# A change to a kernel

A Trainium2 kernel in Tile. Each change is traced through the code before it is run; then its result is given, and at the end why.

## The inputs

From the reference program:

~~~python
D_MODEL = 2048
BATCH = 1
SEQ = 1024
DEPTH = 1
D_MIX = D_MODEL
D_GMLP = D_MIX // 2
D_LRU = D_MIX - D_GMLP
CHUNK = 128
GMLP_HEAD_DIM = 128
N_GMLP_HEADS = D_GMLP // GMLP_HEAD_DIM
LRU_BLOCK = 128
N_LRU_BLOCKS = D_LRU // LRU_BLOCK
CONV_WIDTH = 4
LRU_C = 8.0
D_PLE = 256
EPS = 1e-6
D_IN_PROJ = 3 * D_GMLP + 2 * D_LRU
kernel_name = "hymba_gmlp_rglru_sandwich_ple"
_first_inputs = setup_inputs
_narrow_inputs = setup_inputs
~~~

The reference program's inputs, by name, type and shape:

~~~text
x: float32 [1, 1024, 2048]
p: float32 [1, 1, 1024, 256]
pre_g: float32 [1, 2048]
w_in: float32 [1, 2048, 5120]
gmlp_ln_g: float32 [1, 1024]
gmlp_ln_b: float32 [1, 1024]
gmlp_ws: float32 [1, 8, 128, 128]
gmlp_bs: float32 [1, 8, 128]
conv_w: float32 [1, 4, 1, 1024]
conv_b: float32 [1, 1024]
w_a: float32 [1, 8, 128, 128]
b_a: float32 [1, 8, 128]
w_x: float32 [1, 8, 128, 128]
b_x: float32 [1, 8, 128]
lam: float32 [1, 1024]
gmlp_out_g: float32 [1, 1024]
lru_out_g: float32 [1, 1024]
w_out: float32 [1, 2048, 2048]
post_g: float32 [1, 2048]
w_pe: float32 [1, 256, 2048]
w_pg: float32 [1, 2048, 2048]
~~~

## The kernel

This version passes the check below.

~~~python
from contextlib import ExitStack
import concourse.bass as bass
import concourse.tile as tile
from concourse import mybir
from concourse.masks import make_identity
from concourse._compat import with_exitstack
F32 = mybir.dt.float32
F32R = mybir.dt.float32r
AF = mybir.ActivationFunctionType
ALU = mybir.AluOpType
P = 128
T = 1024
D = 2048
TH = 512
NH = 8
NC = 4
EPS = 1e-6
N_RAW = 5
N_HL = 3
N_ACT = 32
N_LD = 4
N_H = 8
_COLS = [("pre_g", 16), ("ln_g", 8), ("ln_b", 8), ("conv_w", 32), ("conv_b", 8), ("b_a", 8),
         ("b_x", 8), ("lam", 8), ("gmlp_out_g", 8), ("lru_out_g", 8), ("post_g", 16)]
_OFF = {}
_n = 0
for _name, _w in _COLS:
    _OFF[_name] = _n
    _n += _w
NCOL = _n
TWOS = (2, 2, 2, 2)
ONES = (1,) * 8
SET1 = (2, 2, 2, 1, 1)
W_AHEAD = 2
A_AHEAD = 3
@with_exitstack
def block_kernel(ctx: ExitStack, tc: tile.TileContext, xq, pT, w_v, w_l1, w_l2, w_u1, w_u2, w_o4, w_o1, w_o2, w_g4, w_g1,
                 w_g2, w_e, wsT, w_ax, cols, bs, outq):
    nc = tc.nc
    cpool = ctx.enter_context(tc.tile_pool(name="const", bufs=1))
    pool = ctx.enter_context(tc.tile_pool(name="work", bufs=1))
    zp = ctx.enter_context(tc.tile_pool(name="zp", bufs=8, space=bass.MemoryType.PSUM))
    dpool = ctx.enter_context(tc.tile_pool(name="spill", bufs=1, space=bass.MemoryType.DRAM))
    HALF = [slice(0, TH), slice(TH, T)]
    load, store = nc.sync, nc.scalar
    def dram(name, *shape):
        return dpool.tile(list(shape), F32, name=name)
    def quarters(name):
        return [[dram(f"{name}{q}_{c}", P, 2, TH) for c in range(NC)] for q in range(4)]
    xn_d, y_d, yn_d, o_d, h_d = (quarters(n) for n in ("xn", "y", "yn", "o", "h"))
    m_d = [[dram(f"m{h}_{j}", P, TH) for j in range(2)] for h in range(NH)]
    def parts(name, n, names):
        return [{k: dram(f"{name}{u}_{k}", P, TH) for k in names} for u in range(n)]
    cv = cpool.tile([P, NCOL], F32, name="cv")
    ones_r = cpool.tile([P, P], F32R, name="ones_r")
    ones = ones_r.bitcast(F32)
    ident = cpool.tile([P, P], F32, name="ident")
    def col(name, i):
        o = _OFF[name] + i
        return cv[:, o:o + 1]
    def t_raw():
        return pool.tile([P, T], F32, tag="raw", bufs=N_RAW, name="w_raw")
    def t_act(name, dtype=F32, shape=(P, 2, TH)):
        return pool.tile(list(shape), dtype, tag="act", bufs=N_ACT, name=name)
    def t_ld(name, shape=(P, 2, TH), dtype=F32):
        return pool.tile(list(shape), dtype, tag="ld", bufs=N_LD, name=name)
    def t_h(name):
        return pool.tile([P, TH], F32, tag="h", bufs=N_H, name=name)
    def psum(name="z"):
        return zp.tile([P, TH], F32, tag="z", name=name)
    def sub(out, a, b, engine=None):
        (engine or nc.vector).tensor_tensor(out=out, in0=a, in1=b, op=ALU.subtract)
    def add(out, a, b, engine=None):
        (engine or nc.vector).tensor_tensor(out=out, in0=a, in1=b, op=ALU.add)
    def mul(out, a, b, engine=None):
        (engine or nc.vector).tensor_tensor(out=out, in0=a, in1=b, op=ALU.mult)
    def copy(out, src):
        nc.scalar.activation(out=out, in_=src, func=AF.Copy)
    def split(hi, lo, src):
        copy(hi, src)
        sub(lo, src, hi.bitcast(F32))
    def rsqrt_small(dst, src, n):
        s = cpool.tile([P, n], F32, tag=f"rs_s{n}", bufs=2, name="rs_s")
        nc.scalar.activation(out=s, in_=src, func=AF.Sqrt)
        nc.vector.reciprocal(out=dst, in_=s)
        mul(s, dst, dst)
        mul(s, s, src)
        nc.vector.tensor_scalar(out=s, in0=s, scalar1=-0.5, scalar2=1.5, op0=ALU.mult, op1=ALU.add)
        mul(dst, dst, s)
    def rms_small(accs, n, dst):
        m = dst.shape[1]
        ps = psum("g")
        for j in range(m):
            for i, acc in enumerate(accs):
                nc.tensor.matmul(ps[:, j:j + 1], lhsT=acc[:, j * P:(j + 1) * P], rhs=ones[:, 0:1],
                                 start=i == 0, stop=i == len(accs) - 1)
        v = cpool.tile([P, m], F32, tag=f"rms_v{m}", bufs=2, name="rms_v")
        nc.vector.tensor_scalar(out=v, in0=ps[:, 0:m], scalar1=1.0 / n, scalar2=EPS,
                                op0=ALU.mult, op1=ALU.add)
        rsqrt_small(dst, v, m)
    def spread(src, dst):
        hi = cpool.tile([P, 4], F32R, tag="sp_hi", bufs=2, name="sp_hi")
        lo = cpool.tile([P, 4], F32R, tag="sp_lo", bufs=2, name="sp_lo")
        split(hi, lo, src)
        dgs = []
        for r in (hi, lo):
            dgs.append(pool.tile([P, 4, P], F32R, tag="h", bufs=N_H, name="diag"))
            nc.vector.tensor_tensor(out=dgs[-1], in0=ident.unsqueeze(1).broadcast_to([P, 4, P]),
                                    in1=r.bitcast(F32).unsqueeze(2).broadcast_to([P, 4, P]), op=ALU.mult)
        yield 1
        ps = psum("g")
        for i, dg in enumerate(dgs):
            nc.tensor.matmul(ps, lhsT=ones_r, rhs=dg.rearrange("p a b -> p (a b)"),
                             start=i == 0, stop=i == 1)
        copy(dst, ps)
    def add_sq(acc, src, first, tmp=None):
        if first:
            nc.scalar.activation(out=acc, in_=src, func=AF.Square)
        else:
            tmp = t_h("sq") if tmp is None else tmp
            nc.scalar.activation(out=tmp, in_=src, func=AF.Square)
            add(acc, acc, tmp)
    smalls = {}
    def norm(accs, n, s, j, wait):
        yield wait
        for acc in accs[1:]:
            add(accs[0], accs[0], acc)
        hi, lo = (pool.tile([P, TH], F32R, tag="h", bufs=N_H, name="sq" + k) for k in "hl")
        split(hi, lo, accs[0])
        yield 1
        ps, v, r, dst = psum("g"), t_h("var"), t_h("std"), pool.tile([P, TH], F32, tag="s", bufs=4, name="s")
        for i, a in enumerate((hi, lo)):
            nc.tensor.matmul(ps, lhsT=ones_r, rhs=a, start=i == 0, stop=i == 1)
        nc.vector.tensor_scalar(out=v, in0=ps, scalar1=1.0 / n, scalar2=EPS, op0=ALU.mult, op1=ALU.add)
        nc.scalar.activation(out=r, in_=v, func=AF.Sqrt)
        if j:
            yield 1
        nc.vector.reciprocal(out=dst, in_=r)
        mul(r, dst, dst)
        mul(r, r, v)
        nc.vector.tensor_scalar(out=r, in0=r, scalar1=-0.5, scalar2=1.5, op0=ALU.mult, op1=ALU.add)
        mul(dst, dst, r)
        s[j] = dst
    def norm_x(accs, n, s, j, wait):
        yield wait
        small = cpool.tile([P, 4], F32, tag="small", bufs=4, name="small")
        smalls[j] = small
        rms_small(accs, n, small)
        yield 1
        dst = pool.tile([P, TH], F32, tag="s", bufs=4, name="s")
        yield from spread(small, dst)
        s[j] = dst
    marks, steps, tasks, early = [], [], [], {}
    def load_late(out, src):
        ins = load.dma_start(out=out, in_=src)
        if marks:
            tc.add_manual_dep(ins.ins, marks[-1].ins.name,
                              mybir.DependencyInfo(mybir.DependencyClass.Sync, mybir.DependencyReason.DATA),
                              reason="load_late")
    def spawn(task):
        wait(task, [0, task])
    def wait(task, entry):
        n = next(task, None)
        if n is not None:
            entry[0] = n
            tasks.append(entry)
    def tick():
        for entry in tasks[:]:
            entry[0] -= 1
            if entry[0] <= 0 and entry in tasks:
                tasks.remove(entry)
                wait(entry[1], entry)
    def has(d, j):
        while j not in d:
            assert tasks, j
            print("forced", j, len(marks))
            tick()
        return d[j]
    class Step:
        def __init__(self, load, prep, mm, post=None, acts=()):
            self.load, self.prep, self.mm, self.post, self.acts = load, prep, mm, post, list(acts)
            self.raws, self.hl, self.lead = None, None, A_AHEAD
            steps.append(self)
    def prepare(m):
        for f in steps[m].acts:
            f()
        steps[m].acts = ()
    def issue():
        n = 0
        while n < len(steps):
            for m in range(n, min(n + W_AHEAD + 2, len(steps))):
                if steps[m].raws is None:
                    steps[m].raws = steps[m].load()
                if steps[m].hl is None and m <= n + W_AHEAD:
                    steps[m].hl = steps[m].prep(*steps[m].raws)
                if n == 0:
                    prepare(m)
            tick()
            for m in range(n, min(n + A_AHEAD + 1, len(steps))):
                if m - n <= steps[m].lead:
                    prepare(m)
            for f in early.get(n, ()):
                f()
            steps[n].mm(steps[n].hl)
            steps[n].hl = None
            if steps[n].post is not None:
                steps[n].post()
            n += 1
        while tasks:
            tick()
    def weights(src, start=False):
        raw = t_raw()
        if start:
            for c in HALF:
                load.dma_start(out=raw[:, c], in_=src[:, c])
        else:
            load.dma_start(out=raw, in_=src)
        return raw
    def heads(raw, start=False):
        hl = pool.tile([P, 2, T], F32R, tag="hl", bufs=N_HL, name="w_hl")
        for c in HALF if start else (slice(0, T),):
            split(hl[:, 0, c], hl[:, 1, c], raw[:, c])
        return hl
    class Acts:
        def __init__(self, name, fetch, t_d=None, made_t=False):
            self.fetch, self.made, self.made_t = fetch, {}, made_t
            self.t1_d, self.t2_d = t_d or [[dram(f"{name}t{n}_{c}", P, 2, TH) for c in range(NC)] for n in (1, 2)]
        def put(self, v, c, src):
            a = t_act("a" + v + "h", F32R), t_act("a" + v + "l", F32R)
            split(a[0], a[1], src)
            self.made[v, c] = a
        def again(self, d, c):
            t = t_ld("t")
            load_late(t, d[c])
            return t
        def make(self, v, c):
            if (v, c) in self.made:
                return
            if v in ("11", "21"):
                self.put(v, c, self.fetch({"11": 0, "21": 2}[v], c))
            elif v in ("T1", "T2") and self.made_t:
                self.put(v, c, self.again(self.t2_d if v == "T2" else self.t1_d, c))
            elif v in ("T1", "T2"):
                x11, x12 = self.fetch(0, c), self.fetch(1, c)
                sub(x11, x12, x11)
                x22 = self.fetch(3, c)
                t2 = t_ld("t2")
                sub(t2, x22, x11)
                store.dma_start(out=self.t2_d[c], in_=t2)
                self.put("T2", c, t2)
                store.dma_start(out=self.t1_d[c], in_=x11)
                self.put("T1", c, x11)
            elif v in ("T3", "22"):
                x12, x22 = self.fetch(1, c), self.fetch(3, c)
                sub(x12, x22, x12)
                self.put("T3", c, x12)
                self.put("22", c, x22)
            else:
                x21, t2 = self.fetch(2, c), self.again(self.t2_d, c)
                sub(x21, x21, t2)
                self.put("T4", c, x21)
        def calls(self, v, cs):
            return [lambda v=v, c=c: self.make(v, c) for c in cs]
    class Acts3(Acts):
        def make(self, v, c):
            if (v, c) in self.made:
                return
            if v in ("T1", "T2"):
                x11, x12 = self.fetch(0, c), self.fetch(1, c)
                sub(x12, x12, x11)
                self.put("T1", c, x12)
                x22 = self.fetch(3, c)
                sub(x22, x22, x12)
                store.dma_start(out=self.t2_d[c], in_=x22)
                self.put("T2", c, x22)
            elif v == "T4":
                x21, t2 = self.fetch(2, c), self.again(self.t2_d, c)
                sub(x21, x21, t2)
                self.put("T4", c, x21)
            else:
                Acts.make(self, v, c)
    class Group:
        def __init__(self, w, n, acts):
            self.w, self.n, self.acts = w, n, acts
            self.raws, self.s_d = {}, None
        def step(self, get, v, j, qs, prep, fresh=True, post=None):
            m = 8 // self.n
            def mm(hl):
                pss = get()
                for i in range(m):
                    kp = j * m + i
                    a = [x[:, kp % 2] for x in self.acts.made[v, kp // 2]]
                    for n, (w, x) in enumerate(((0, 0), (1, 0), (0, 1))):
                        for u, ps in enumerate(pss):
                            o = (i * self.n + u) * P
                            ins = nc.tensor.matmul(ps, lhsT=hl[:, w, o:o + P], rhs=a[x],
                                                   start=fresh and kp == 0 and n == 0,
                                                   stop=kp == 7 and n == 2, skip_group_check=True)
                            if (i, n, u) == (0, 0, 0):
                                marks.append(ins)
            def loads():
                return [weights(self.s_d[j] if q == "s" else self.w[j, q]) for q in qs]
            return Step(loads, prep, mm, (lambda: [f() for f in post]) if post else None,
                        self.acts.calls(v, range(j * m // 2, (j * m + m + 1) // 2)))
        def bank(self):
            pss = []
            def get():
                if not pss:
                    pss.extend(psum() for _ in range(self.n))
                return pss
            return get
        def each(self, f, get, last):
            return [lambda u=u: f(u, get()[u]) for u in range(self.n)] if last else []
        def set1a(self, p1):
            tiles, end = range(self.n), self.n - 1
            self.pa = self.bank()
            for j in tiles:
                self.step(self.pa, "11", j, (0,), heads, True,
                          self.each(p1, self.pa, j == end))
        def set1b(self, p2):
            tiles, end = range(self.n), self.n - 1
            pb = self.bank()
            for j in tiles:
                self.step(pb, "21", j, (1,), heads, True, self.each(p2, pb, j == end))
        def set1c(self, u2):
            tiles, end = range(self.n), self.n - 1
            def prep(a21, a22, a11, j):
                add(a21, a21, a22)
                sub(a22, a21, a11)
                if self.s_d is None:
                    self.raws["s1", j] = a21
                else:
                    store.dma_start(out=self.s_d[j], in_=a21)
                return heads(a22)
            for j in tiles:
                self.step(self.pa, "T2", j, (2, 3, 0), lambda *a, j=j: prep(*a, j), False, self.each(u2, self.pa, j == end))
        def set1d(self, u4):
            tiles, end = range(self.n), self.n - 1
            for j in tiles:
                self.step(self.pa, "T1", j, ("s",) if self.s_d else (),
                          lambda *s1, j=j: heads(*s1 or (self.raws.pop(("s1", j)),)), False,
                          self.each(u4, self.pa, j == end))
        def alone_6(self, p6):
            pb, end = self.bank(), self.n - 1
            def prep(a21, a22, a11, j):
                add(a21, a21, a22)
                sub(a22, a21, a11)
                self.raws["s1", j] = a21
                return heads(a22)
            for j in range(self.n):
                self.step(pb, "T2", j, (2, 3, 0), lambda *a, j=j: prep(*a, j), True, self.each(p6, pb, j == end))
        def alone_5(self, p5):
            pb, end = self.bank(), self.n - 1
            for j in range(self.n):
                self.step(pb, "T1", j, (), lambda j=j: heads(self.raws.pop(("s1", j))), True,
                          self.each(p5, pb, j == end))
        def set2_7(self, p7):
            self.pa = self.bank()
            def prep(a11, a21):
                sub(a11, a11, a21)
                self.raws["s3"] = a11
                return heads(a11)
            self.step(self.pa, "T3", 0, (0, 2), prep, True, self.each(p7, self.pa, True))
        def s4(self, a12):
            add(a12, a12, self.raws.pop("s3"))
            return a12
        def set2_4(self, p74, late, hold=False):
            def prep(a22=None, a12=None):
                if late:
                    return heads(self.raws.pop("22"))
                hl = heads(a22)
                t = self.raws["s4"] = t_act("s4", shape=(P, T)) if hold else a12
                sub(t, a12, a22)
                if hold:
                    spawn(summed())
                return hl
            def summed():
                yield 1
                self.s4(self.raws["s4"])
            self.step(self.pa, "T4", 0, () if late else (3, 1), prep, False, self.each(p74, self.pa, True))
        def set2_3(self, p3, late, hold=False):
            pb = self.bank()
            def prep(a12=None, a22=None):
                if late:
                    self.raws["22"] = a22
                    sub(a12, a12, a22)
                else:
                    a12 = self.raws.pop("s4")
                return heads(a12 if hold else self.s4(a12))
            self.step(pb, "22", 0, (1, 3) if late else (), prep, True, self.each(p3, pb, True))
    def groups(w, sizes, acts):
        at = 0
        for n in sizes:
            yield at, Group(w[at:at + n], n, acts)
            at += n
    sums = [0]
    def sum_places(n):
        sums[0] += 1
        return [dram(f"s{sums[0]}_{j}", P, T) for j in range(n)]
    def set1(w, at, sizes, acts, make, lead=2, early_half=False):
        both = []
        for n in sizes:
            both.append((Group(w[at:at + n], n, acts), make(at, n)))
            at += n
        more = list(both)
        def one(k):
            for g, f in more[:1]:
                if k:
                    g.set1b(f.p2)
                    more.pop(0)
                else:
                    g.set1a(f.p1)
        for k in (0, 1) * lead:
            one(k)
        for g, f in both[:-2]:
            g.set1c(f.u2)
            one(0)
            g.set1d(f.u4)
            one(1)
        for g, f in both[-2:]:
            if early_half:
                g.s_d = sum_places(g.n)
            g.set1c(f.u2)
        for g, f in both[-2:]:
            g.set1d(f.u4)
    def ahead(at, calls):
        for i, f in enumerate(calls):
            early.setdefault(at[i * len(at) // len(calls)], []).append(f)
    class First1:
        def __init__(self, d, at, done):
            self.d, self.at, self.done, self.t = d, at, done, {}
        def p1(self, u, ps):
            self.t[u] = t_h("c11")
            copy(self.t[u], ps)
        def p2(self, u, ps):
            t = self.t[u]
            add(t, t, ps)
            self.done(self.at + u, t)
        def put(self, k, u, ps):
            t = t_h(k)
            copy(t, ps)
            store.dma_start(out=self.d[self.at + u][k], in_=t)
        def u2(self, u, ps):
            self.put("u2", u, ps)
        def u4(self, u, ps):
            self.put("u4", u, ps)
    class Units:
        def __init__(self, name, w4, w1, w2, acts, done, held=()):
            self.d = parts(name, NH, ("p1", "u2", "u4"))
            self.w4, self.w1, self.w2 = w4, w1, w2
            self.acts, self.done, self.held, self.t = acts, done, held, {}
        def set_a(self):
            for n in (0, 4):
                g = Group(self.w4[n:n + 4], 4, self.acts)
                g.set1b(lambda u, ps, n=n: self.p2(n + u, ps))
                g.set1a(lambda u, ps, n=n: self.p1(n + u, ps))
        def p2(self, u, ps):
            self.t[u] = t_h("c11")
            copy(self.t[u], ps)
        def p1(self, u, ps):
            p1, t = t_h("p1"), self.t.pop(u)
            copy(p1, ps)
            store.dma_start(out=self.d[u]["p1"], in_=p1)
            add(t, t, ps)
            self.done(u, 0, t)
        def set_b(self):
            for at, m in [(0, 2)] + [(u, 1) for u in range(2, NH)]:
                g = Group((self.w1 if m == 2 else self.w2)[at:at + m], m, self.acts)
                n = len(steps)
                g.alone_6(lambda u, ps, at=at: self.p6(at + u, ps))
                g.alone_5(lambda u, ps, at=at: self.p5(at + u, ps))
                steps[n].acts.extend(lambda u=u: self.load1(u) for u in range(at, at + m))
        def load1(self, u):
            self.t[u] = t_h("p1")
            load_late(self.t[u], self.d[u]["p1"])
        def p6(self, u, ps):
            t = self.t[u]
            add(t, t, ps)
            store.dma_start(out=self.d[u]["u2"], in_=t)
        def p5(self, u, ps):
            t = t_h("u4")
            add(t, self.t.pop(u), ps)
            store.dma_start(out=self.d[u]["u4"], in_=t)
        def set_c(self):
            gs = [Group(self.w2[u:u + 1], 1, self.acts) for u in range(NH)]
            hold = self.held
            free = [u for u in range(2, NH) if u not in hold]
            order = [(7, 0), (3, 0), (7, 1), (3, 1), (4, 0), (4, 1)]
            order += [(k, u) for u in free for k in (7, 3, 4)]
            for us in (hold[:2], hold[2:]):
                order += [(k, u) for k in (7, 4) for u in us]
            f = {7: lambda u: gs[u].set2_7(lambda _, ps: self.p7(u, ps)),
                 4: lambda u: gs[u].set2_4(lambda _, ps: self.p74(u, ps), u not in hold, u in hold),
                 3: lambda u: gs[u].set2_3(lambda _, ps: self.p3(u, ps), u not in hold, u in hold)}
            for k, u in order + [(3, u) for u in hold]:
                n = len(steps)
                f[k](u)
                if k == 7:
                    steps[n].acts.append(lambda u=u: self.load3(u))
                self.also(steps[n], k, u)
        def also(self, step, k, u):
            pass
        def load3(self, u):
            self.t[u] = t_act("u42")
            for i, k in enumerate(("u4", "u2")):
                load_late(self.t[u][:, i], self.d[u][k])
        def p7(self, u, ps):
            t = t_h("c22")
            add(t, self.t[u][:, 0], ps)
            self.done(u, 3, t)
        def p74(self, u, ps):
            t = self.t[u][:, 1]
            add(t, t, ps)
            self.done(u, 2, t)
        def p3(self, u, ps):
            t = self.t[u][:, 0]
            add(t, t, ps)
            self.done(u, 1, t)
    store.dma_start(out=cv, in_=cols)
    make_identity(nc, ident)
    nc.vector.tensor_scalar(out=ones_r, in0=ident, scalar1=0.0, scalar2=1.0, op0=ALU.mult, op1=ALU.add)
    cs = cpool.tile([P, 8], F32, name="cs")
    ncs = cpool.tile([P, 8], F32, name="ncs")
    def softplus8():
        lam = cv[:, _OFF["lam"]:_OFF["lam"] + 8]
        y, z, z2, q = (cpool.tile([P, 8], F32, name=f"lam_{n}") for n in ("y", "z", "z2", "q"))
        nc.scalar.activation(out=y, in_=lam, func=AF.Abs)
        nc.scalar.activation(out=y, in_=y, func=AF.Exp, scale=-1.0)
        nc.vector.tensor_scalar(out=z, in0=y, scalar1=2.0, scalar2=None, op0=ALU.add)
        nc.vector.reciprocal(out=z, in_=z)
        mul(z, z, y)
        mul(z2, z, z)
        nc.vector.memset(q, 1.0 / 19.0)
        for d in (17, 15, 13, 11, 9, 7, 5, 3, 1):
            mul(q, q, z2)
            nc.vector.tensor_scalar(out=q, in0=q, scalar1=1.0 / d, scalar2=None, op0=ALU.add)
        mul(q, q, z)
        nc.vector.tensor_scalar(out=z2, in0=lam, scalar1=-1.0, scalar2=0.0, op0=ALU.mult, op1=ALU.max)
        nc.vector.scalar_tensor_tensor(out=q, in0=q, scalar=2.0, in1=z2, op0=ALU.mult, op1=ALU.add)
        nc.vector.tensor_scalar(out=cs, in0=q, scalar1=8.0, scalar2=None, op0=ALU.mult)
        nc.vector.tensor_scalar(out=ncs, in0=q, scalar1=-8.0, scalar2=None, op0=ALU.mult)
    xr, rb = {}, {}
    accx = [t_act("accx") for _ in range(2)]
    order = [(i, c) for i in range(2) for c in range(NC)]
    def load_x(q, c):
        t = xr[q, c] = t_act("xr")
        if (q, c) == (0, 0):
            for e in range(2):
                load.dma_start(out=t[:, e], in_=xq[q, c][:, e])
        else:
            load.dma_start(out=t, in_=xq[q, c])
    def square_x(q, c):
        j = q % 2
        if (q, c) == (j, 0):
            nc.scalar.activation(out=accx[j], in_=xr[q, c], func=AF.Square)
        else:
            tmp = t_ld("xsq")
            nc.scalar.activation(out=tmp, in_=xr[q, c], func=AF.Square)
            add(accx[j], accx[j], tmp)
    v_d = [dram(f"v{tb}", P, 2, TH) for tb in range(8)]
    st = cpool.tile([P, 8, 2, 6], F32, name="st")
    xs = {}
    def split_x(q, c):
        a = t_act("xsh", F32R), t_act("xsl", F32R)
        i = q // 2
        for e in range(2):
            g = col("pre_g", 8 * i + 2 * c + e)
            nc.scalar.activation(out=a[0][:, e], in_=xr[q, c][:, e], func=AF.Copy, scale=g)
            nc.vector.scalar_tensor_tensor(out=a[1][:, e], in0=xr[q, c][:, e], scalar=g,
                                           in1=a[0][:, e].bitcast(F32), op0=ALU.mult, op1=ALU.subtract)
        xs[0] = a
    def v_pass(j, n):
        pss = []
        def mm(i, c, hl, a):
            if not pss:
                pss.extend(psum() for _ in range(4))
            for e in range(2):
                for m, (x, w) in enumerate(((0, 0), (0, 1), (1, 0))):
                    for b, ps in enumerate(pss):
                        ins = nc.tensor.matmul(ps, lhsT=a[x][:, e, b * P:(b + 1) * P],
                                               rhs=hl[:, w, e * TH:(e + 1) * TH],
                                               start=(i, c, e, m) == (0, 0, 0, 0),
                                               stop=(i, c, e, m) == (1, NC - 1, 1, 2))
                        if (e, m, b) == (0, 0, 0):
                            marks.append(ins)
        def out(b):
            has(rb, j)
            t = t_h("v")
            nc.scalar.activation(out=t, in_=pss[b], func=AF.Gelu_apprx_tanh, scale=smalls[j][:, b:b + 1])
            nc.vector.bn_stats(out=st[:, 4 * j + b, n], in_=t)
            store.dma_start(out=v_d[4 * j + b][:, n], in_=t)
        def finish():
            yield 4 if n == 0 else 1
            for b in range(4):
                out(b)
        for i, c in order:
            first = (j, n, i, c) == (0, 0, 0, 0)
            a = []
            def acts(i=i, c=c, a=a):
                if n == 0 and j == 0:
                    load_x(2 * i, c)
                split_x(2 * i + j, c)
                a.extend(xs.pop(0))
                if n == 0:
                    square_x(2 * i + j, c)
                elif j == 0:
                    load_x(2 * i + 1, c)
            def post(i=i, c=c):
                if (i, c) == order[-1]:
                    if n == 0:
                        spawn(norm_x([accx[j][:, 0], accx[j][:, 1]], D, rb, j, 1))
                    spawn(finish())
            Step(lambda i=i, c=c, first=first: [weights(w_v[c, 2 * n + i], first)],
                 lambda raw, first=first: heads(raw, first),
                 lambda hl, i=i, c=c, a=a: mm(i, c, hl, a), post, [acts])
        return steps[-len(order):]
    def fetch_x(q, c):
        t = t_ld("xn")
        if (q, c) not in xr:
            load_late(t, xn_d[q][c])
            return t
        x = xr.pop((q, c))
        for e in range(2):
            nc.vector.scalar_tensor_tensor(out=t[:, e], in0=x[:, e],
                                           scalar=col("pre_g", 8 * (q // 2) + 2 * c + e),
                                           in1=has(rb, q % 2), op0=ALU.mult, op1=ALU.mult)
        store.dma_start(out=xn_d[q][c], in_=t)
        return t
    ax1 = Acts("x", fetch_x)
    v_pass(0, 0)
    v_pass(0, 1)
    first = len(steps)
    v_pass(1, 0)
    v_pass(1, 1)
    steps[first].acts.append(softplus8)
    ahead(range(first + 2, first + 10), ax1.calls("11", range(NC)) + ax1.calls("21", range(NC)))
    first = len(steps)
    l_d = parts("l", NH, ("c11", "u2", "u4"))
    u_d = parts("u", NH, ("p7", "p74", "p3"))
    set1(w_l1, 0, SET1, ax1, lambda at, n: First1(
        l_d, at, lambda u, t: store.dma_start(out=l_d[u]["c11"], in_=t)))
    def mixing():
        ws = pool.tile([P, NH, P], F32, tag="acc", bufs=1, name="ws")
        load_late(ws, wsT)
        for h in range(NH):
            nc.gpsimd.affine_select(out=ws[:, h], in_=ws[:, h], compare_op=ALU.is_ge, fill=0.0,
                                    base=0, pattern=[[1, P]], channel_multiplier=-1)
        mb = t_ld("mb", (P, NH, P))
        load_late(mb, bs.broadcast_to([P, NH * P]).rearrange("p (h t) -> p h t", h=NH))
        mv = cpool.tile([P, 8, 2], F32, name="mv")
        var = cpool.tile([P, 8], F32, name="var")
        rv = cpool.tile([P, 8], F32, name="rv")
        for tb in range(8):
            nc.vector.bn_aggr(out=mv[:, tb], in_=st[:, tb].rearrange("p a b -> p (a b)"))
        nc.vector.tensor_scalar(out=var, in0=mv[:, :, 1], scalar1=EPS, scalar2=None, op0=ALU.add)
        rsqrt_small(rv, var, 8)
        yield 2
        for n in range(2):
            ps = psum("g")
            nc.tensor.matmul(ps, lhsT=ones, rhs=ws[:, 4 * n:4 * n + 4, :], start=True, stop=True)
            for h in range(4 * n, 4 * n + 4):
                o = (h - 4 * n) * P
                nc.vector.scalar_tensor_tensor(out=mb[:, h], in0=ps[:, o:o + P], scalar=col("ln_b", h),
                                               in1=mb[:, h], op0=ALU.mult, op1=ALU.add)
        for n in range(4):
            gv = []
            for tb in (2 * n, 2 * n + 1):
                t = t_ld("gv", (P, T))
                load_late(t, v_d[tb].rearrange("p a b -> p (a b)"))
                nc.vector.tensor_scalar(out=t, in0=t, scalar1=mv[:, tb, 0:1],
                                        scalar2=rv[:, tb:tb + 1], op0=ALU.subtract, op1=ALU.mult)
                gv.append(t)
            yield 2
            for h in range(0, NH, 2):
                ps = psum("g")
                for k in range(2):
                    for i in range(2):
                        nc.tensor.matmul(ps[:, (2 * k + i) * P:(2 * k + i + 1) * P],
                                         lhsT=gv[i][:, (h + k) * P:(h + k + 1) * P], rhs=ws[:, h + k],
                                         start=True, stop=True)
                m = t_h("m")
                for k in range(2):
                    o = slice(2 * k * P, 2 * (k + 1) * P)
                    nc.vector.scalar_tensor_tensor(
                        out=m[:, o].rearrange("p (c t) -> p c t", c=2),
                        in0=ps[:, o].rearrange("p (c t) -> p c t", c=2), scalar=col("ln_g", h + k),
                        in1=mb[:, h + k].unsqueeze(1).broadcast_to([P, 2, P]), op0=ALU.mult, op1=ALU.add)
                    store.dma_start(out=m_d[h + k][n // 2][:, (n % 2) * 2 * P:(n % 2 + 1) * 2 * P], in_=m[:, o])
                if h % 4:
                    yield 1
    ax2 = Acts("x", fetch_x, (ax1.t1_d, ax1.t2_d))
    ahead(range(first - 2, first + 6, 2), ax1.calls("T2", range(NC)))
    ahead([first + 9], [lambda: spawn(mixing())])
    first = len(steps)
    ahead(range(first - 6, first - 1), ax2.calls("T3", range(NC)))
    acc = {}
    def new_acc(name):
        acc[name] = pool.tile([P, T], F32, tag="acc", bufs=1, name=name)
    class Lru:
        def __init__(self, b):
            self.b = b
        def load(self):
            b = self.b
            if b == 0:
                new_acc("b")
            self.xb, self.g = t_ld("xb"), t_act("gb")
            load_late(self.xb[:, 0], l_d[b]["c11"])
            load_late(self.xb[:, 1], l_d[b]["u4"])
            load_late(self.g[:, 0], l_d[b]["u2"])
            wg = cpool.tile([P, 2 * P], F32, tag="wg", bufs=1, name="wg")
            load_late(wg, w_ax[b])
            self.wgs = cpool.tile([P, 2, 2 * P], F32R, tag="wgs", bufs=1, name="wgs")
            split(self.wgs[:, 0], self.wgs[:, 1], wg)
        def p7(self, u, ps):
            add(self.g[:, 1], self.xb[:, 1], ps)
        def p74(self, u, ps):
            add(self.g[:, 0], self.g[:, 0], ps)
        def p3(self, u, ps):
            add(self.xb[:, 1], self.xb[:, 1], ps)
            spawn(self.rest())
        def rest(self):
            b, g = self.b, self.g.rearrange("p a b -> p (a b)")
            xb = self.xb.rearrange("p a b -> p (a b)")
            xc = t_act("xc", shape=(P, T))
            cw = [col("conv_w", 4 * b + j) for j in range(4)]
            nc.vector.tensor_scalar(out=xc, in0=xb, scalar1=cw[3], scalar2=col("conv_b", b),
                                    op0=ALU.mult, op1=ALU.add)
            for j in (2, 1, 0):
                n = 3 - j
                nc.vector.scalar_tensor_tensor(out=xc[:, n:], in0=xb[:, :T - n], scalar=cw[j],
                                               in1=xc[:, n:], op0=ALU.mult, op1=ALU.add)
            xch, xcl = t_act("xch", F32R, (P, T)), t_act("xcl", F32R, (P, T))
            split(xch, xcl, xc)
            yield 3 if 0 < b < NH - 1 else 5
            pss = {}
            for n in range(2):
                wh, wl = self.wgs[:, 0, n * P:(n + 1) * P], self.wgs[:, 1, n * P:(n + 1) * P]
                pss[n] = [psum("g") for _ in HALF]
                for m, (w, x) in enumerate(((wh, xch), (wh, xcl), (wl, xch))):
                    for ps, s in zip(pss[n], HALF):
                        nc.tensor.matmul(ps, lhsT=w, rhs=x[:, s], start=m == 0, stop=m == 2)
            r, i, th, q = xb, *(t_act(k, shape=(P, T)) for k in ("i", "th", "q"))
            for n, (dst, bias) in enumerate(((r, "b_a"), (i, "b_x"))):
                for ps, s in zip(pss[n], HALF):
                    nc.scalar.activation(out=dst[:, s], in_=ps, func=AF.Sigmoid, bias=col(bias, b))
            nc.scalar.activation(out=q, in_=g, func=AF.Sigmoid)
            nc.scalar.activation(out=th, in_=r, func=AF.Tanh, scale=cs[:, b:b + 1])
            mul(i, i, xc)
            mul(g, g, q)
            nc.scalar.activation(out=r, in_=r, func=AF.Exp, scale=ncs[:, b:b + 1])
            nc.scalar.activation(out=q, in_=r, func=AF.Square)
            nc.vector.scalar_tensor_tensor(out=th, in0=q, scalar=1.0, in1=th, op0=ALU.add, op1=ALU.mult)
            nc.scalar.activation(out=th, in_=th, func=AF.Sqrt)
            nc.vector.memset(th[:, 0:1], 1.0)
            mul(i, i, th)
            nc.vector.tensor_tensor_scan(out=q, data0=r, data1=i, initial=0.0, op0=ALU.mult, op1=ALU.add)
            mul(q, q, g)
            for j, c in enumerate(HALF):
                store.dma_start(out=y_d[2 + j][b // 2][:, b % 2], in_=q[:, c])
            add_sq(acc["b"], q, b == 0, th)
            if b == NH - 1:
                for j, c in enumerate(HALF):
                    spawn(norm([acc["b"][:, c]], D // 2, s_b, j, 6))
    s_b, s_a, s_o = {}, {}, {}
    def put_u(h, k):
        def f(u, ps):
            t = t_h(k)
            copy(t, ps)
            store.dma_start(out=u_d[h][k], in_=t)
        return f
    def for_u(at):
        return Group(w_u2[at:at + 1], 1, ax2), [put_u(at, k) for k in ("p7", "p74", "p3")]
    def for_l(at):
        l = Lru(at)
        return Group(w_l2[at:at + 1], 1, ax2), [l.p7, l.p74, l.p3, l.load]
    def late_two(*both):
        for g, f in both:
            n = len(steps)
            g.set2_7(f[0])
            steps[n].acts.extend(f[3:])
            g.set2_3(f[2], True)
        for g, f in both:
            g.set2_4(f[1], True)
    late_two(for_u(0), for_l(0))
    for at in range(1, NH):
        both = [for_u(at), for_l(at)]
        for g, f in both:
            n = len(steps)
            g.set2_7(f[0])
            steps[n].acts.extend(f[3:])
        for g, f in both:
            g.set2_4(f[1], False)
        for g, f in both:
            g.set2_3(f[2], False)
    ax3 = Acts("x", fetch_x, (ax1.t1_d, ax1.t2_d), made_t=True)
    ahead(range(len(steps) - 2, len(steps)), ax3.calls("11", range(NC)))
    class LastU:
        def __init__(self, at, n):
            self.at, self.n, self.t = at, n, {}
        def load(self, j):
            for n in range(self.n):
                h = self.at + n
                if j:
                    t = t_act("p37")
                    self.t[n, 1, "u"], self.t[n, 1, "g"] = t[:, 0], t[:, 1]
                    load_late(t[:, 0], u_d[h]["p3"])
                    load_late(t[:, 1], u_d[h]["p7"])
                    self.t[n, 1, "m"] = t_h("m")
                else:
                    t = t_act("p74m")
                    self.t[n, 0, "g"], self.t[n, 0, "m"] = t[:, 0], t[:, 1]
                    load_late(t[:, 0], u_d[h]["p74"])
                load_late(self.t[n, j, "m"], m_d[h][j])
        def gated(self, n, j):
            h = self.at + n
            m, u, g = (self.t.pop((n, j, k)) for k in ("m", "u", "g"))
            nc.scalar.activation(out=u, in_=u, func=AF.Gelu_apprx_tanh)
            nc.vector.scalar_tensor_tensor(out=m, in0=u, scalar=0.5, in1=m, op0=ALU.mult, op1=ALU.mult)
            nc.scalar.activation(out=u, in_=g, func=AF.Tanh, scale=0.5)
            nc.vector.scalar_tensor_tensor(out=g, in0=u, scalar=1.0, in1=g, op0=ALU.add, op1=ALU.mult)
            mul(m, m, g)
            store.dma_start(out=y_d[j][h // 2][:, h % 2], in_=m)
            if (h, j) == (0, 0):
                new_acc("a")
            if self.at < NH - 4:
                add_sq(acc["a"][:, HALF[j]], m, h == 0, u)
                return
            nc.scalar.activation(out=u, in_=m, func=AF.Square)
            if h < NH - 2:
                add(acc["a"][:, HALF[j]], acc["a"][:, HALF[j]], u)
                return
            squares_a[j].append(u)
            if h == NH - 1:
                spawn(norm([acc["a"][:, HALF[j]], *squares_a[j]], D // 2, s_a, j, 3))
        def p1(self, n, ps):
            self.t[n, 0, "u"] = t_h("u0")
            copy(self.t[n, 0, "u"], ps)
        def p2(self, n, ps):
            add(self.t[n, 0, "u"], self.t[n, 0, "u"], ps)
        def u2(self, n, ps):
            g = self.t[n, 0, "g"]
            add(g, g, ps)
            self.gated(n, 0)
        def u4(self, n, ps):
            u, g = self.t[n, 1, "u"], self.t[n, 1, "g"]
            add(g, g, ps)
            add(u, u, ps)
            self.gated(n, 1)
    squares_a = {0: [], 1: []}
    lasts = []
    def last_u(at, n):
        lasts.append(LastU(at, n))
        return lasts[-1]
    first = len(steps)
    set1(w_u1, 0, TWOS, ax3, last_u, early_half=True)
    for l, ns in zip(lasts, ((8, 12), (16, 20), (24, 28), (26, 30))):
        for j, n in enumerate(ns):
            steps[first + n].acts.append(lambda l=l, j=j: l.load(j))
    def scale(t, gs, s):
        for e, g in enumerate(gs):
            nc.vector.scalar_tensor_tensor(out=t[:, e], in0=t[:, e], scalar=g, in1=s, op0=ALU.mult, op1=ALU.mult)
    normed = set()
    def fetch_y(q, c):
        t = t_ld("y")
        if (q, c) in normed:
            load_late(t, yn_d[q][c])
            return t
        normed.add((q, c))
        load_late(t, y_d[q][c])
        i, j = q // 2, q % 2
        s = has(s_b if i else s_a, j)
        scale(t, [col("lru_out_g" if i else "gmlp_out_g", 2 * c + e) for e in range(2)], s)
        store.dma_start(out=yn_d[q][c], in_=t)
        return t
    started, squares = set(), {0: [], 1: []}
    def done_o(u, q, t):
        store.dma_start(out=o_d[q][u // 2][:, u % 2], in_=t)
        j = q % 2
        if u >= NH - 2 and q > 0:
            sq = t_h("sq")
            nc.scalar.activation(out=sq, in_=t, func=AF.Square)
            squares[j].append(sq)
            if len(squares[j]) == (2, 4)[j]:
                spawn(norm([acc["o"][:, HALF[j]], *squares[j]], D, s_o, j, 1))
            return
        if not started:
            new_acc("o")
        add_sq(acc["o"][:, HALF[j]], t, j not in started)
        started.add(j)
    def three_sets(units, acts, late, at21, at11, at_t):
        first = len(steps)
        units.set_a()
        for n in range(late):
            steps[first + n].lead = n + 1
        ahead([first + n for n in at21], acts.calls("21", range(NC)))
        ahead([first + n for n in at11], acts.calls("11", range(NC)))
        ahead([first + n for n in at_t], acts.calls("T2", range(NC)))
        first = len(steps)
        units.set_b()
        ahead(range(first, first + 12, 3), acts.calls("T3", range(NC)))
        first = len(steps)
        units.set_c()
        ahead(range(first - 1, first + 3), acts.calls("T4", range(NC)))
    ay = Acts3("y", fetch_y)
    three_sets(Units("ou", w_o4, w_o1, w_o2, ay, done_o, (4, 5, 6, 7)), ay, 0, range(-8, -4), range(0, 4), range(3, 15, 3))
    normed_h = set()
    x2 = {}
    def load_x2(q, c):
        x2[q, c] = t_raw().rearrange("p (a b) -> p a b", a=2) if q % 2 else t_act("x2")
        load_late(x2[q, c], xq[q, c])
    def fetch_h(q, c):
        t = t_ld("h")
        if (q, c) in normed_h:
            load_late(t, h_d[q][c])
            return t
        normed_h.add((q, c))
        i, j = q // 2, q % 2
        load_late(t, o_d[q][c])
        if (q, c) not in x2:
            load_x2(q, c)
        x = x2.pop((q, c))
        scale(t, [col("post_g", 8 * i + 2 * c + e) for e in range(2)], has(s_o, j))
        add(t, t, x)
        store.dma_start(out=h_d[q][c], in_=t)
        return t
    ah = Acts3("h", fetch_h)
    pa = []
    def make_p():
        for k in range(2):
            t = t_ld("p")
            load_late(t, pT[k].rearrange("p (j t) -> p j t", j=2))
            pa.append((t_act("pah", F32R), t_act("pal", F32R)))
            split(pa[k][0], pa[k][1], t)
    class OutUnits(Units):
        def __init__(self):
            Units.__init__(self, "zu", w_g4, w_g1, w_g2, ah, self.out)
            self.z_d = [dram(f"z{u}", P, TH) for u in range(NH)]
            self.h, self.hl, self.e = {}, {}, {}
        def also(self, step, k, u):
            if k == 3:
                return
            if k == 7:
                step.acts.append(lambda: self.load_e(u))
            step.acts.append(lambda: self.load_h(u, k == 7))
            mm = step.mm
            step.mm = lambda hl: (self.beside(u, k == 7), mm(hl))
        def load_e(self, u):
            if not pa:
                make_p()
            raw = t_raw()
            load_late(raw[:, 0:TH], w_e[u])
            self.hl[u] = t_act("we", F32R)
            split(self.hl[u][:, 0], self.hl[u][:, 1], raw[:, 0:TH])
        def load_h(self, u, j):
            t = t_ld("hz")
            for i in range(2):
                load_late(t[:, i], h_d[2 * i + j][u // 2][:, u % 2])
                self.h[u, 2 * i + j] = t[:, i]
            if j == 0:
                self.t[u, "c11"] = t_h("c11")
                load_late(self.t[u, "c11"], self.z_d[u])
        def beside(self, u, j):
            for i in range(2):
                ps = self.e[u, 2 * i + j] = psum("e")
                for k in range(2):
                    o = (2 * i + k) * P
                    for n, (w, x) in enumerate(((0, 0), (1, 0), (0, 1))):
                        nc.tensor.matmul(ps, lhsT=self.hl[u][:, w, o:o + P], rhs=pa[k][x][:, j],
                                         start=k == 0 and n == 0, stop=k == 1 and n == 2)
            if j == 0:
                self.out(u, 0, self.t.pop((u, "c11")))
        def out(self, u, q, t):
            if (u, q) not in self.e:
                store.dma_start(out=self.z_d[u], in_=t)
                return
            nc.scalar.activation(out=t, in_=t, func=AF.Sigmoid)
            mul(t, t, self.e.pop((u, q)))
            add(t, t, self.h.pop((u, q)))
            store.dma_start(out=outq[q, u], in_=t)
    first = len(steps)
    ahead(range(first - 6, first - 2), [lambda q=q, c=c: load_x2(q, c) for q in (2, 0) for c in range(NC)])
    three_sets(OutUnits(), ah, 3, range(-1, 3), range(3, 7), range(4, 16, 3))
    issue()
def kernel(**inputs):
    import numpy as np
    import concourse.bacc as bacc
    from concourse.bass_utils import run_bass_kernel_spmd
    f = {k: np.asarray(v) for k, v in inputs.items()}
    def units(n1, n2, k1, k2, sizes):
        tiles = []
        at = 0
        for n in sizes:
            m = 8 // n
            for j in range(n):
                kq = []
                for w in (n1, n2):
                    for k in (k1, k2):
                        a = w[k + j * m * P:k + (j + 1) * m * P, at * P:(at + n) * P]
                        kq.append(a.reshape(m, P, n * P).transpose(1, 0, 2).reshape(P, T))
                tiles.append(np.stack(kq))
            at += n
        return np.stack(tiles)
    w_in = f["w_in"][0]
    w_out = f["w_out"][0]
    w_pg = f["w_pg"][0]
    u, v, ga, xb, gb = (w_in[:, 1024 * i:1024 * (i + 1)] for i in range(5))
    wv = []
    for j in range(4):
        wv.append(np.stack([v[k + 256 * j:k + 256 * (j + 1), n:n + 512].reshape(2, P, 512)
                            .transpose(1, 0, 2).reshape(P, T) for n in (0, 512) for k in (0, 1024)]))
    o_n = (w_out[:, :1024], w_out[:, 1024:], 0, 1024)
    g_n = (w_pg[:, :1024], w_pg[:, 1024:], 0, 1024)
    cols = {
        "pre_g": f["pre_g"][0].reshape(16, P).T,
        "ln_g": f["gmlp_ln_g"][0].reshape(8, P).T,
        "ln_b": f["gmlp_ln_b"][0].reshape(8, P).T,
        "conv_w": f["conv_w"][0].reshape(4, 8, P).transpose(2, 1, 0).reshape(P, 32),
        "conv_b": f["conv_b"][0].reshape(8, P).T,
        "b_a": f["b_a"][0].T,
        "b_x": f["b_x"][0].T,
        "lam": f["lam"][0].reshape(8, P).T,
        "gmlp_out_g": f["gmlp_out_g"][0].reshape(8, P).T,
        "lru_out_g": f["lru_out_g"][0].reshape(8, P).T,
        "post_g": f["post_g"][0].reshape(16, P).T,
    }
    arrays = {
        "xq": f["x"][0].T.reshape(2, 4, 2, P, 2, TH).transpose(0, 4, 1, 3, 2, 5).reshape(4, 4, P, 2, TH),
        "pT": f["p"][0, 0].T.reshape(2, P, T),
        "w_v": np.stack(wv),
        "w_l1": units(xb, gb, 0, 1024, SET1),
        "w_l2": units(xb, gb, 0, 1024, ONES),
        "w_u1": units(u, ga, 0, 1024, TWOS),
        "w_u2": units(u, ga, 0, 1024, ONES),
        "w_o4": units(*o_n, (4, 4)),
        "w_o1": units(*o_n, TWOS[:1]),
        "w_o2": units(*o_n, ONES),
        "w_g4": units(*g_n, (4, 4)),
        "w_g1": units(*g_n, TWOS[:1]),
        "w_g2": units(*g_n, ONES),
        "w_e": f["w_pe"][0].reshape(2, P, 2, NH, P).transpose(3, 1, 2, 0, 4).reshape(NH, P, TH),
        "wsT": f["gmlp_ws"][0].transpose(2, 0, 1),
        "w_ax": np.concatenate([f["w_a"][0], f["w_x"][0]], axis=2),
        "cols": np.concatenate([cols[n] for n, _ in _COLS], axis=1),
        "bs": f["gmlp_bs"][0].reshape(1, NH * P),
    }
    arrays = {k: np.ascontiguousarray(v) for k, v in arrays.items()}
    nc = bacc.Bacc("TRN2", target_bir_lowering=False, num_devices=1, dynamic_dma_scratch_size=1024)
    args = [nc.dram_tensor(k, v.shape, mybir.dt.from_np(v.dtype), kind="ExternalInput").ap()
            for k, v in arrays.items()]
    args.append(nc.dram_tensor("outq", (4, NH, P, TH), F32, kind="ExternalOutput").ap())
    with tile.TileContext(nc) as tc:
        block_kernel(tc, *args)
    r = run_bass_kernel_spmd(nc, [arrays], core_ids=[0])
    out = r.results[0]["outq"].reshape(2, 2, NH, P, TH)
    return np.ascontiguousarray(out.transpose(1, 4, 0, 2, 3).reshape(T, D)).reshape(1, T, D)
~~~

## The check

Each version is built for the chip and then run in the instruction-level simulator with its race detector on. The run must end, and the outputs must be finite and agree with the reference within bounds. A version can fail by a data race, a semaphore race, a deadlock, NaN or inf, wrong values, a read of memory that it has not written, or a refusal by the build. The simulator fills memory that was never written with NaN and refuses most reads of bytes that still belong to an earlier tile. Tile gives a tile its slot at its first write; tiles of one tag take their slots in the order in which the code first writes them, while other ready work may be reordered; a deadlock over slots is found when the kernel is built.

## Change 1, to the kernel above

~~~diff
--- before.py
+++ after.py
@@ -859,19 +859,27 @@
     def scale(t, gs, s):
         for e, g in enumerate(gs):
             nc.vector.scalar_tensor_tensor(out=t[:, e], in0=t[:, e], scalar=g, in1=s, op0=ALU.mult, op1=ALU.mult)
-    normed = set()
-    def fetch_y(q, c):
-        t = t_ld("y")
-        if (q, c) in normed:
-            load_late(t, yn_d[q][c])
+    class Fetch:
+        def __init__(self, name, src_d, done_d, make):
+            self.name, self.src_d, self.done_d, self.make_one = name, src_d, done_d, make
+            self.pend, self.normed = {}, set()
+        def begin(self, q, c):
+            if (q, c) not in self.pend:
+                t = self.pend[q, c] = t_ld(self.name)
+                load_late(t, (self.done_d if (q, c) in self.normed else self.src_d)[q][c])
+        def __call__(self, q, c):
+            self.begin(q, c)
+            t = self.pend.pop((q, c))
+            if (q, c) not in self.normed:
+                self.normed.add((q, c))
+                self.make_one(q, c, t)
+                store.dma_start(out=self.done_d[q][c], in_=t)
             return t
-        normed.add((q, c))
-        load_late(t, y_d[q][c])
+    def normed_y(q, c, t):
         i, j = q // 2, q % 2
         s = has(s_b if i else s_a, j)
         scale(t, [col("lru_out_g" if i else "gmlp_out_g", 2 * c + e) for e in range(2)], s)
-        store.dma_start(out=yn_d[q][c], in_=t)
-        return t
+    fetch_y = Fetch("y", y_d, yn_d, normed_y)
     started, squares = set(), {0: [], 1: []}
     def done_o(u, q, t):
         store.dma_start(out=o_d[q][u // 2][:, u % 2], in_=t)
@@ -887,42 +895,37 @@
             new_acc("o")
         add_sq(acc["o"][:, HALF[j]], t, j not in started)
         started.add(j)
-    def three_sets(units, acts, late, at21, at11, at_t):
+    def three_sets(units, acts, late, at21, at11, at_t, lead_t):
+        def made(v, at, qs, lead=0):
+            at = list(at)
+            ahead([n - lead for n in at], [lambda c=c: [acts.fetch.begin(q, c) for q in qs] for c in range(NC)])
+            ahead(at, acts.calls(v, range(NC)))
         first = len(steps)
         units.set_a()
         for n in range(late):
             steps[first + n].lead = n + 1
-        ahead([first + n for n in at21], acts.calls("21", range(NC)))
-        ahead([first + n for n in at11], acts.calls("11", range(NC)))
-        ahead([first + n for n in at_t], acts.calls("T2", range(NC)))
+        made("21", [first + n for n in at21], (2,))
+        made("11", [first + n for n in at11], (0,))
+        made("T2", [first + n for n in at_t], (0, 1, 3), lead_t)
         first = len(steps)
         units.set_b()
-        ahead(range(first, first + 12, 3), acts.calls("T3", range(NC)))
+        made("T3", range(first + 1, first + 13, 3), (1, 3), 1)
         first = len(steps)
         units.set_c()
-        ahead(range(first - 1, first + 3), acts.calls("T4", range(NC)))
+        made("T4", range(first - 1, first + 3), (2,))
     ay = Acts3("y", fetch_y)
-    three_sets(Units("ou", w_o4, w_o1, w_o2, ay, done_o, (4, 5, 6, 7)), ay, 0, range(-8, -4), range(0, 4), range(3, 15, 3))
-    normed_h = set()
+    three_sets(Units("ou", w_o4, w_o1, w_o2, ay, done_o, (4, 5, 6, 7)), ay, 0, range(-8, -4), range(0, 4), range(3, 15, 3), 2)
     x2 = {}
     def load_x2(q, c):
         x2[q, c] = t_raw().rearrange("p (a b) -> p a b", a=2) if q % 2 else t_act("x2")
         load_late(x2[q, c], xq[q, c])
-    def fetch_h(q, c):
-        t = t_ld("h")
-        if (q, c) in normed_h:
-            load_late(t, h_d[q][c])
-            return t
-        normed_h.add((q, c))
+    def normed_h(q, c, t):
         i, j = q // 2, q % 2
-        load_late(t, o_d[q][c])
+        scale(t, [col("post_g", 8 * i + 2 * c + e) for e in range(2)], has(s_o, j))
         if (q, c) not in x2:
             load_x2(q, c)
-        x = x2.pop((q, c))
-        scale(t, [col("post_g", 8 * i + 2 * c + e) for e in range(2)], has(s_o, j))
-        add(t, t, x)
-        store.dma_start(out=h_d[q][c], in_=t)
-        return t
+        add(t, t, x2.pop((q, c)))
+    fetch_h = Fetch("h", o_d, h_d, normed_h)
     ah = Acts3("h", fetch_h)
     pa = []
     def make_p():
@@ -979,7 +982,7 @@
             store.dma_start(out=outq[q, u], in_=t)
     first = len(steps)
     ahead(range(first - 6, first - 2), [lambda q=q, c=c: load_x2(q, c) for q in (2, 0) for c in range(NC)])
-    three_sets(OutUnits(), ah, 3, range(-1, 3), range(3, 7), range(4, 16, 3))
+    three_sets(OutUnits(), ah, 3, range(-1, 3), range(3, 7), range(6, 18, 3), 0)
     issue()
 def kernel(**inputs):
     import numpy as np
~~~

### Trace

1. Hunks in order.
- Hunk 1: `fetch_y` becomes `Fetch`, with `begin` (takes an "ld" tile, loads it) and `__call__` (pop, normalise, store). It touches tag "ld" (`N_LD = 4`), `y_d`, `yn_d`, `s_a`, `s_b`.
- Hunk 2: `three_sets` gains `made`, which schedules `begin` at step `n - lead`. T3 moves one step later with lead 1. The y call has `lead_t` 2. `fetch_h` becomes `Fetch` over `o_d`, `h_d`; `load_x2` now follows `scale` ("raw", "act").
- Hunk 3: the h call's `at_t` becomes `range(6, 18, 3)`, lead 0.

2. Step counts. `set_a` makes two groups of n=4, each `set1b` (4 steps, "21") then `set1a` (4 steps, "11"): 16 steps. In `set_b` the group m=2 gives b, b+1 (T2) and b+2, b+3 (T1), and each of six single groups gives 2 steps: 16 steps. In `set_c`, c and c+1 use T3 and 22, and the first T4 step is c+4. In `issue`, iteration n runs `prepare` up to n+3, then `early[n]`, then `mm`.

3. Can a `begin` be left with nobody to pop it? This happens if `make` returns at `if (v, c) in self.made` before the begin runs, or if it ran between begin and the scheduled call without consuming the entry.
- y "21": `early` at first-8..first-5; step `first` is prepared at first-3, so the early call is first.
- y "11": at first..first+3. Step first+4+j needs c=j (m=2) and is prepared at first+1+j, one iteration after `early[first+j]`.
- y T2: begins at first+1, 4, 7, 10, makes at 3, 6, 9, 12. Step b = first+16 is prepared at first+13.
- T3: begins at b, b+3, b+6, b+9, makes one later. Step c = b+16 is prepared at b+13.
- T4: c-1..c+2. Step c+4 (n=1, m=8, `range(0, 4)`) is prepared at c+1 and needs all four c. In the passing code, iteration c+1 makes c=2 and c=3 in `prepare`, and the early calls at c+1 and c+2 return at once.

4. Follow T4 under the change. In iteration c+1, `prepare(c+4)` makes T4 for c=2 and c=3; each `__call__` begins and pops `(2,c)`. Then `early[c+1]` runs `begin(2, 2)`: `(2, 2)` is not in `pend`, so a new "ld" tile is loaded from `done_d` and never popped. Iteration c+2 does the same for `(2, 3)`. These tiles have a DMA write and no reader. A tile's release depends on its accessors, here the load alone, so the slot returns once the load ends. The source `yn_d[2][c]` was stored by the "21" make. The cost is two dead loads, and no later fetch of q=2 picks them up.

5. h call, `late` = 3. Step first+n has lead n+1, so step `first` is prepared at first-1, first+1 at first-1, first+2 at first-1, and first+3 at first. "21" c=0..2 is therefore made in `prepare` at first-1, before `early[first-1]`, and c=3 at first. The begins of `(2, c)` at first-1..first+2 all come late: `(2,c)` is in `normed`, the load reads `h_d[2][c]`, already stored, and the entry stays in `pend`.

6. Those four entries are not dead. T4 later calls `self.fetch(2, c)`. `begin` finds `(2, c)` in `pend`, and the pop returns the tile loaded about 32 steps earlier. `sub(x21, x21, t2)` reads it at c-1 or later. The data are right, but each tile holds an "ld" slot from first-1+c until T4. That is four tiles against `N_LD = 4`.

7. Is the claim about `prepare` order exact? The test is `if m - n <= steps[m].lead` for m in n..n+3. At n = first-1: m=first has difference 1 against lead 1, first+1 has 2 against 2, first+2 has 3 against 3. All are prepared. Step first+j is `set1b` j with `calls("21", range(j*2//2, (2j+3)//2))` = c=j. `ahead` maps call i to `at[i]`: first-1, first, first+1, first+2 for c = 0..3. At n = first, m=first+3 has default lead 3 and is prepared, so c=3 is made before `early[first+2]`. All four begins follow their makes, as step 5 stated.

8. Run the "ld" slots forward. Step first+4 ("11", c=0) is prepared at first+1. By then `(2,0)` and `(2,1)` are held; `(0,0)` takes a third slot and frees after its split and store. `early[first+1]` takes `(2,2)`: three held. At first+2, `prepare` makes "11" c=1 in the fourth slot, then `early[first+2]` takes `(2,3)`: four held. At first+3, `prepare(first+6)` calls `fetch(0, 2)`, a new "ld" tile whose first write follows the four held tiles in tag order.

9. Can a held slot free first? The reader of `(2,0)` is the T4 `sub`, which also reads `t2 = self.again(self.t2_d, c)`. That is another "ld" tile, written later in tag order than the `(0,2)` tile, and its source `t2_d` comes from T2 makes that need "ld" tiles too. So `(0,2)` waits for a release, the release waits for `sub`, and `sub` waits for a tile that must be written after `(0,2)`. The cycle holds on every schedule.

10. Remaining places.
- h "11": the begins at first+3..first+6 also follow their makes (first+1..first+4), leaving `(0,c)` pending until T2 at first+6+3c. This would add more held tiles.
- y T2 with lead 2: begin holds three of four slots. At first+1, `prepare(first+4)` finds c=0 made; `early[first+1]` runs "11" c=1 first (appended earlier), then three begins. "11" c=2 and c=3 each pass through the fourth slot, which frees after its split. That part fits, unless late tasks hold an "ld" tile; `Lru.xb` belongs to an earlier phase.
- Stale source: y T2 `begin(0, 1)` at first+4 follows "11" c=1, so it reads `yn_d`, written. `begin(0,0)` at first+1 follows "11" c=0 at first. Loads of `y_d[1]` and `y_d[3]` at first+1 follow the `gated` stores of the previous phase.
- `normed_h`: `scale` before `load_x2` uses the same engines and operands; `has(s_o, j)` still precedes the read.

11. Weighing. The values stay right, and the y phase fits in four slots. The h phase leaves four `(2,c)` tiles pending until T4, which fills tag "ld" at first+2, and the next "ld" tile can never get a slot. This is a certain slot cycle, met when the kernel is built, before any run. The forecast is a deadlock.

Verdict before the run: it deadlocks (chance of passing: 4 in 100).

### Result

The version deadlocked.

~~~text
DeadlockException: Deadlock detected!
Tile h_9191 (needed by I-9192, InstDMACopy from kernel.py::155) is waiting for a slot of tag 'ld' of pool 'work' (bufs=4); all of that tag's slots are held by h_9007, h_9061, h_9114, h_9160.
Tile z_9605 (needed by I-9609, InstMatmult from kernel.py::296) is waiting for a slot of tag 'z' (without tag= or offset=, a tile's tag is its name) of pool 'zp' (bufs=8); all of that tag's slots are held by z_9252, z_9253, z_9254, z_9255, z_9423, z_9424, z_9425, z_9426.
Tile w_raw_9539 (needed by I-9540, InstDMACopy from kernel.py::217) is waiting for a slot of tag 'raw' of pool 'work' (bufs=5); all of that tag's slots are held by w_raw_9324, w_raw_9335, w_raw_9462, w_raw_9473, w_raw_9510.
Tile w_hl_9536 (needed by I-9537, InstActivation from kernel.py::78) is waiting for a slot of tag 'hl' of pool 'work' (bufs=3); all of that tag's slots are held by w_hl_9235, w_hl_9280, w_hl_9507.
If the tiles on a line above must be live at the same time, raise bufs= for their tag or give some of them another tag.
  line 1054, in kernel: with tile.TileContext(nc) as tc:
~~~

## Trying a fix

Steps 5 to 9 found it: `h_9007`, `h_9061`, `h_9114`, `h_9160` are likely the `(2, c)` tiles, `h_9191` `(0, 2)`; lines `z`, `raw`, `hl` likely follow. `made` must skip begins whose activation exists, including steps 4 and 10 and h's T2 `c=3`, prepared at first+14.

~~~diff
--- before.py
+++ after.py
@@ -899,5 +899,6 @@
         def made(v, at, qs, lead=0):
             at = list(at)
-            ahead([n - lead for n in at], [lambda c=c: [acts.fetch.begin(q, c) for q in qs] for c in range(NC)])
+            ahead([n - lead for n in at], [lambda c=c: [acts.fetch.begin(q, c) for q in qs if (v, c) not in acts.made]
+                                           for c in range(NC)])
             ahead(at, acts.calls(v, range(NC)))
         first = len(steps)
~~~

A late `begin` now takes no tile, so only entries whose make is still to come stay in `pend`: three for T2, two for T3. The y phase then peaks at four "ld" tiles, exactly `N_LD`. In h, T2 `c=3` comes from `prepare` beside four live "raw" tiles, leaving one slot that its two `load_x2` calls use in turn. These tight counts are the remaining risk; both close, so a pass is likely. Chance of passing: 88 in 100.

The patched version passed the check.

The run confirms that no slot cycle remains; the patched version was not run on a chip. The patch cures the fault. It gives up the late begins: those of "21" and "11" in the h call, T2's `c=3` there, and T4's `c=2` and `c=3` in both calls. Starting `range(6, 18, 3)` two steps earlier, at `range(4, 16, 3)`, would bring T2's `c=3` back before its `prepare` at first+14; one step earlier would not, because `early[first+14]` runs after that `prepare`. No run tried that.

## Why change 1 failed

The deciding rule comes from the check and the message: tiles of one tag are first written in code order, and at most `bufs` of them hold a slot at once.

In the original, `fetch_h` took its tile only inside `make`, after `if (v, c) in self.made: return`, so a call that came late took nothing. `made` schedules `begin` outside that test.

On a chip. The build stops while the instructions are being ordered, so no program exists and nothing reaches a chip.

The trace in hindsight. Steps 5 to 9 decided it, and those steps hold. Step 10 has two false details, and neither changes the verdict. `y_d[3]` is stored by `Lru.rest`, not by `gated`. The h T2 make for c=3 runs at first+14, in `prepare` of step first+17, not at first+15, so the begins of `(0, 3)`, `(1, 3)` and `(3, 3)` at first+15 also come late, which the trace missed. The message names `h` holders and an `h` waiter, so the build got past the y phase's "ld" tiles: step 4's unread tiles give their slots back, and step 10's doubt, "unless late tasks hold an "ld" tile", does not stop that phase.

To carry over. When a fetch is split into an early load and a later consumer, run the schedule by iteration and check that each early load comes before the call meant to pop it, or takes no tile when it comes late. Count the tiles left pending against `bufs` of their tag, up to their real reader.
